# A change to a kernel

A Trainium2 kernel in raw Bass. Each change is traced through the code before it is run; then its result is given, and at the end why.

## The inputs

From the reference program:

~~~python
D_MODEL = 1024
BATCH = 1
SEQ = 512
DEPTH = 1
DEC_BATCH = 8
DEC_SEQ = 4
PAST_LEN = 4096
PAGE_SIZE = 128
SB_HEADS = 8
SB_HEAD_DIM = 64
SB_WIDTH = SB_HEADS * SB_HEAD_DIM
SB_Q_BLOCK = 128
SB_BIAS_INIT = -6.0
HG_HEADS = 8
HG_DK = 64
HG_DV = 64
HG_WIDTH_K = HG_HEADS * HG_DK
HG_WIDTH_V = HG_HEADS * HG_DV
HG_CHUNK = 32
N_GROUPS = 4
EXPERTS_PER_GROUP = 8
N_EXPERTS = N_GROUPS * EXPERTS_PER_GROUP
TOP_K = 2
D_FF_EXPERT = 512
MOE_BLOCK = 64
RMS_EPS = 1e-6
D_IN = 3 * SB_WIDTH + 2 * HG_WIDTH_K + 2 * HG_WIDTH_V + 2 * D_MODEL
kernel_name = "hybrid_stickbreak_hgrn2_hmoe_step"
_drawn_inputs = setup_inputs
def setup_inputs(seed: int = 0) -> dict:
    key = jax.random.key(seed)
    ks = jax.random.split(key, 24)
    f32 = jnp.float32
    n_pages = PAST_LEN // PAGE_SIZE
    n_used = DEC_BATCH * n_pages
    n_pool = n_used + n_used // 4
    def nrm(k, shape, scale):
        return jax.random.normal(k, shape, f32) * scale
    return {
        "x_prompt": nrm(ks[0], (BATCH, SEQ, D_MODEL), 1.0),
        "x_sample": nrm(ks[1], (DEC_BATCH, DEC_SEQ, D_MODEL), 1.0),
        "cache_k": nrm(ks[2], (DEPTH, n_pool, PAGE_SIZE, SB_HEADS, SB_HEAD_DIM), 1.0),
        "cache_v": nrm(ks[3], (DEPTH, n_pool, PAGE_SIZE, SB_HEADS, SB_HEAD_DIM), 1.0),
        "page_table": jax.random.permutation(ks[4], n_pool)[:n_used].reshape(DEC_BATCH, n_pages).astype(jnp.int32),
        "state_hgrn": nrm(ks[5], (DEPTH, DEC_BATCH, HG_HEADS, HG_DK, HG_DV), 0.5),
        "norm1_w": 1.0 + nrm(ks[6], (DEPTH, D_MODEL), 0.01),
        "w_in": nrm(ks[7], (DEPTH, D_MODEL, D_IN), D_MODEL ** -0.5),
        "q_norm_w": 1.0 + nrm(ks[8], (DEPTH, SB_HEAD_DIM), 0.01),
        "k_norm_w": 1.0 + nrm(ks[9], (DEPTH, SB_HEAD_DIM), 0.01),
        "sb_bias": SB_BIAS_INIT + nrm(ks[23], (DEPTH, SB_HEADS), 0.1),
        "lb_logits": nrm(ks[10], (DEPTH + 1, HG_WIDTH_K), 0.1),
        "hg_norm_w": 1.0 + nrm(ks[11], (DEPTH, HG_DV), 0.01),
        "w_branch_a": nrm(ks[12], (DEPTH, SB_WIDTH, D_MODEL), SB_WIDTH ** -0.5),
        "w_branch_b": nrm(ks[13], (DEPTH, HG_WIDTH_V, D_MODEL), HG_WIDTH_V ** -0.5),
        "w_out": nrm(ks[14], (DEPTH, D_MODEL, D_MODEL), D_MODEL ** -0.5),
        "norm2_w": 1.0 + nrm(ks[15], (DEPTH, D_MODEL), 0.01),
        "w_group_router": nrm(ks[16], (DEPTH, D_MODEL, N_GROUPS), D_MODEL ** -0.5),
        "b_group_router": nrm(ks[17], (DEPTH, N_GROUPS), 0.01),
        "w_expert_router": nrm(ks[18], (DEPTH, D_MODEL, N_EXPERTS), D_MODEL ** -0.5),
        "b_expert_router": nrm(ks[19], (DEPTH, N_EXPERTS), 0.01),
        "w_gate_exp": nrm(ks[20], (DEPTH, N_EXPERTS, D_MODEL, D_FF_EXPERT), D_MODEL ** -0.5),
        "w_up_exp": nrm(ks[21], (DEPTH, N_EXPERTS, D_MODEL, D_FF_EXPERT), D_MODEL ** -0.5),
        "w_down_exp": nrm(ks[22], (DEPTH, N_EXPERTS, D_FF_EXPERT, D_MODEL), D_FF_EXPERT ** -0.5),
    }
def setup_inputs(seed=0):
    import zlib
    import numpy as np
    out = dict(_drawn_inputs(seed))
    spreads = {}
    factors = {'norm1_w': 2.885,
     'q_norm_w': 8.0,
     'k_norm_w': 5.229,
     'sb_bias': 13.775,
     'hg_norm_w': 7.348,
     'norm2_w': 3.977,
     'b_group_router': 41.04,
     'b_expert_router': 3.963}
    for name, (base, spread) in spreads.items():
        noise = np.random.default_rng([zlib.crc32(name.encode()), seed]).standard_normal(out[name].shape)
        drawn = base * np.exp(spread * noise) if base else spread * noise
        out[name] = jnp.asarray(drawn.astype(out[name].dtype))
    for name, factor in factors.items():
        out[name] = (out[name] * factor).astype(out[name].dtype)
    return out
~~~

## The kernel

This version passes the check below. Parts that the changes do not touch are left out, as marked.

~~~python
from contextlib import ExitStack
import concourse.bass as bass
from concourse import mybir
F32 = mybir.dt.float32
I32 = mybir.dt.int32
U32 = mybir.dt.uint32
ALU = mybir.AluOpType
ACT = mybir.ActivationFunctionType
AX_X = mybir.AxisListType.X
P = 128
D = 1024
KD = D // P
SEQ = 512
NB = 8
TQ = 4
TS = NB * TQ
T = SEQ + TS
TH = T // 2
NT = 5
ROWS = [P] * 4 + [TS]
H = 8
DH = 64
CT = H * DH // P
W = H * DH
PAGE = 128
NPAGES = 32
GP = 4
NGRP = NPAGES // GP
# ... lines 29 to 32 left out
FF = 512
FJ = FF // P
BLK = 64
# ... lines 36 to 39 left out
EPS = 1e-6
# ... lines 41 to 44 left out
class Chain:
# ... lines 46 to 50 left out
    def wait(self):
        self.eng.wait_ge(self.sem, self.base + self.n)
def hybrid_step(nc, a):
    ctx = ExitStack()
    with ctx:
        def sb(name, shape, dt=F32):
            return ctx.enter_context(nc.sbuf_tensor(name, shape, dt))
        signals = {}
        def S(name):
            if name not in signals:
                signals[name] = ctx.enter_context(nc.semaphore(name))
            return signals[name]
        ps = ctx.enter_context(nc.psum_tensor("ps", [P, 8, 512], F32))
        xg_dram = nc.dram_tensor("expert_rows", [NBLK * BLK, D], F32).ap()
        yg_dram = nc.dram_tensor("expert_outs", [NBLK * BLK, D], F32).ap()
        ident = sb("ident", [P, P])
        ones = sb("ones", [P, P])
        tri_ge = sb("tri_ge", [P, P])
        headones = sb("headones", [P, P])
# ... lines 70 to 74 left out
        sq_le = sb("sq_le", [TS, TS])
        sq_gt = sb("sq_gt", [TS, TS])
        new_m = sb("new_m", [TS, 256])
        new_neg = sb("new_neg", [TS, 256])
        in_b = sb("in_b", [TS, NB])
        w1c = sb("w1c", [P, KD])
        qkg = sb("qkg", [P, 3])
        bias8 = sb("bias8", [P, H])
        bias32 = sb("bias32", [P, 32])
        ss = sb("ss", [P, 8])
        rstd = sb("rstd", [P, 8])
        ss2 = sb("ss2", [P, 8])
        rstd2 = sb("rstd2", [P, 8])
        hT = sb("hT", [P, KD, T])
        osbT = sb("osbT", [P, CT, T])
        ybT = sb("ybT", [P, CT, T])
        ARENA = 40960
        arena = sb("arena", [P, ARENA])
        def carve(off, *dims):
            n = 1
            for d in dims:
                n *= d
            assert off + n <= ARENA, (off, dims)
            v = arena[:, off:off + n]
            if len(dims) == 2:
                v = v.rearrange("p (a b) -> p a b", a=dims[0])
            if len(dims) == 3:
                v = v.rearrange("p (a b c) -> p a b c", a=dims[0], b=dims[1])
            return v
        wring = carve(0, 3, KD, 512)
        qT = carve(12288, CT, T)
        kT = carve(14464, CT, T)
        vtok = carve(16640, NT, W)
        hqT = carve(19200, CT, T)
        ftok = carve(21376, NT, W)
        itok = carve(23936, NT, W)
        gT = carve(26496, CT, T)
        A0 = 28672
        xt = carve(A0, NT, D)
        kout = carve(A0 + 5120, NT, W)
        sq = carve(A0 + 7680, CT, T)
        rs = carve(A0 + 9856, CT, T)
        a_z = carve(A0, AZ)
        a_e = carve(A0 + 1280, AZ)
        a_ln = carve(A0 + 2560, AZ)
        a_t = carve(A0 + 3840, AZ)
        a_L = carve(A0 + 8960, AZ)
        a_A = carve(A0 + 5120, 2, AZ)
# ... lines 123 to 145 left out
        d_A = carve(D0 + 1792, 4, 128)
# ... lines 147 to 149 left out
        n_e = carve(D0 + 3072, 256)
        n_t = carve(D0 + 3328, 256)
        n_L = carve(D0 + 3584, 256)
# ... lines 153 to 185 stand in the diff
        x_tok = [a["x_prompt"][0, P * i:P * i + P, :] for i in range(4)] + [
            a["x_sample"].rearrange("b q d -> (b q) d")]
        w_in = a["w_in"][0].rearrange("(p k) n -> p k n", k=KD)
        w_br = [a[n][0].rearrange("(c p) n -> p c n", p=P) for n in ("w_branch_a", "w_branch_b")]
        CHUNKS = [("cols", qT), ("cols", kT), ("rows", vtok), ("cols", hqT), ("rows", ftok), ("rows", itok),
                  ("cols", gT)]
        JOBS = [(c, j) for c, (kind, _) in enumerate(CHUNKS) for j in range(4 if kind == "cols" else NT)]
# ... lines 193 to 199 stand in the diff
            return v.rearrange("p (a b) -> p a b", a=n)
        def diag3(off):
            return each(arena[:, off:off + 1536], 3)[:, :, 0:P]
# ... lines 203 to 226 left out
        def _(sp):
            for i in range(NT):
                sp.dma_start(xt[0:ROWS[i], i, :], x_tok[i]).then_inc(S("x_loaded"), 16)
            for c in range(len(CHUNKS)):
                if c >= 3:
                    sp.wait_ge(S("projected"), CHUNK_END[c - 3])
                sp.dma_start(wring[:, c % 3], w_in[:, :, 512 * c:512 * c + 512]).then_inc(S(f"w_in_{c % 3}"), 16)
                if c == 5:
# ... lines 235 to 239 left out
                    sp.wait_ge(S("k_rows"), NT)
# ... lines 241 to 246 left out
            st_in = a["state_hgrn"][0].rearrange("b (c e) k v -> e k b c v", e=2)
            st_out = a["new_hgrn_sample"][0].rearrange("b (c e) k v -> e k b c v", e=2)
            for e in range(2):
# ... lines 250 to 255 stand in the diff
                sp.dma_start(p_out[e], state[64 * e:64 * e + 64, 0, :, 64 * e:64 * e + 64]
                             ).then_inc(S("states_stored"), 16)
            sp.wait_ge(S("sample_states"), NB)
            for e in range(2):
                for b in range(NB):
                    sp.dma_start(st_out[e, :, b], state0[64 * e:64 * e + 64, b, :, 64 * e:64 * e + 64]
# ... lines 262 to 293 stand in the diff
                sp.dma_start(xg[0:BLK, u, :], xg_dram[bass.ds(n * BLK, BLK), :]).then_inc(S(f"rows_{u}"), 16)
            def expert_weights(n, u, e):
                late = not (isinstance(n, int) and n < 2)
                if late:
                    sp.wait_ge(S("gate_up"), n - 1)
                sp.dma_start(wgv[u], a["w_gate_exp"][0, bass.ds(e, 1)].rearrange("a (p k) f -> (a p) k f", k=KD)
                             ).then_inc(S(f"w_gate_exp_{u}"), 16)
                sp.dma_start(wuv[u], a["w_up_exp"][0, bass.ds(e, 1)].rearrange("a (p k) f -> (a p) k f", k=KD)
                             ).then_inc(S(f"w_up_exp_{u}"), 16)
                if not (isinstance(n, int) and n == 0):
                    expert_rows(n, u)
                if late:
# ... lines 306 to 314 stand in the diff
            expert_weights(1, 1, 1)
            with sp.Fori(1, NE // 2) as it:
# ... lines 317 to 320 left out
            with sp.Fori(0, NOVF) as i:
                e = sp.value_load(tab[0:1, bass.ds(i, 1)], min_val=0, max_val=NE - 1)
                with sp.If(i < novf):
# ... lines 324 to 330 left out
                    sp.dma_start(xg[0:BLK, 0, :], xg_dram[bass.ds((NE + i) * BLK, BLK), :]).then_inc(S("extra_loaded"), 16)
# ... lines 332 to 334 left out
            for i in range(NT):
                sp.wait_ge(S("y_rows"), i + 1)
                dst = a["y_prompt"][0, P * i:P * i + P, :] if i < 4 else a["y_sample"].rearrange("b q d -> (b q) d")
                sp.dma_start(dst, x2[0:ROWS[i], i, :]).then_inc(S("y_stored"), 16)
            sp.wait_ge(S("y_stored"), 16 * NT)
# ... lines 340 to 342 left out
        def _(pool):
            chain = Chain(pool, S("pool_chain"))
            def select(v, pattern, op, fill, base, cm):
                chain(nc.gpsimd.affine_select(out=v, in_=v, compare_op=op, fill=fill, base=base, pattern=pattern,
                                              channel_multiplier=cm))
            for t, v in ((ident, 0.0), (ones, 1.0), (tri_ge, 1.0), (headones, 1.0), (mask_lt, 1.0), (neg_lt, 0.0),
                         (tri_le, 1.0), (chk_le, 1.0), (chk_gt, 1.0), (sq_le, 1.0), (sq_gt, 1.0), (new_m, 1.0),
                         (new_neg, 0.0), (in_b, 1.0)):
                chain(nc.gpsimd.memset(t[:, :], v))
            chain(nc.gpsimd.memset(flat(ybT), 0.0))
            chain.wait()
            select(ident[:, :], [[-1, P]], ALU.not_equal, 1.0, 0, 1)
            select(tri_ge[:, :], [[-1, P]], ALU.is_ge, 0.0, 0, 1)
# ... lines 356 to 368 left out
            chain.wait()
# ... lines 370 to 378 left out
            chain.wait()
# ... lines 380 to 382 left out
            pool.dma_start(xg_dram[0:full * P, :].rearrange("(n p) d -> p n d", p=P),
                           flat(ybT)[:, 0:D].unsqueeze(1).to_broadcast([P, full, D])).then_inc(S("rows_zeroed"), 16)
# ... lines 385 to 390 left out
            nc.gpsimd.memset(arena[:, 0:8192], 0.0).then_inc(S("states_zero"), 1)
            pool.wait_ge(S("x2"), 1)
            chain(nc.gpsimd.iota(gcol_i, pattern=[[1, NG], [0, EG]], base=0, channel_multiplier=0))
            chain(nc.gpsimd.iota(ecol_i, pattern=[[1, NE]], base=0, channel_multiplier=0))
            chain.wait()
# ... lines 396 to 399 left out
            for i in range(NT):
                for k in range(2):
                    pool.indirect_dma_start(
                        out=xg_dram, out_offset=bass.IndirectOffsetOnAxis(
                            ap=slot_i[0:ROWS[i], 2 * i + k:2 * i + k + 1].bitcast(U32), axis=0),
                        in_=h2[0:ROWS[i], i, :], in_offset=None).then_inc(S("h2_scattered"), 16)
# ... lines 406 to 421 left out
        def _(pe):
            mm = nc.tensor.matmul
            turn = nc.tensor.transpose
            pe.wait_ge(S("constants"), 1)
            for i, r in enumerate(ROWS):
                pe.wait_ge(S("x_normed"), i + 1)
                for kk in range(2):
                    n = 2 * i + kk
                    if n >= 4:
                        pe.wait_ge(S("hT"), n - 3)
                    for c in range(4):
                        cols = xt[0:r, i, :].rearrange("p (m k) -> p k m", k=KD)[:, 4 * kk + c, :]
                        last = turn(ps[:, 4 + n % 4, P * c:P * c + r], cols, ident[0:r, 0:r])
                    last.then_inc(S("x_turned"), 1)
            pe.wait_ge(S("hT"), 2 * NT)
            def project(n):
                c, j = JOBS[n]
                bank = 4 + 2 * (n % 2)
# ... lines 440 to 443 left out
                for k in range(KD):
# ... lines 445 to 448 left out
                    else:
                        last = mm(ps[0:ROWS[j], bank, :], hT[:, k, P * j:P * j + ROWS[j]], wring[:, c % 3, k, :],
                                  start=k == 0, stop=k == KD - 1)
                last.then_inc(S("projected"), 1)
            def head_sums(m):
                pe.wait_ge(S("squares"), m + 1)
                for c in range(CT):
                    if m or c >= 2:
                        pe.wait_ge(S("mean_squares"), 4 * m + max(c - 1, 0))
                    for hf in range(2):
                        last = mm(ps[:, 2 * (c % 2) + hf, 0:TH], headones[:, :], sq[:, c, TH * hf:TH * hf + TH],
                                  start=True, stop=True)
                    last.then_inc(S("head_sums"), 1)
            for n in range(4):
                project(n)
            for n in range(4, 8):
                project(n)
            head_sums(0)
            for n in range(8, QKV):
                project(n)
            head_sums(1)
            pe.wait_ge(S("heads_normed"), 2)
            for i, r in enumerate(ROWS):
                if i >= 4:
                    pe.wait_ge(S("k_rows"), i - 3)
                for c in range(CT):
                    last = turn(ps[0:r, i % 4, P * c:P * c + P], kT[:, c, P * i:P * i + r], ident[:, :])
                last.then_inc(S("k_turned_rows"), 1)
            def attn_scores(h):
                if h:
                    pe.wait_ge(S("attn_args"), h)
                else:
                    pe.wait_ge(S("k_rows"), NT)
# ... lines 482 to 487 left out
            def attn_remain(h):
                pe.wait_ge(S("attn_losses"), h + 1)
                for s in (0, 1, 3, 2):
                    o = SB_OFF[s]
                    bank, c0 = o // 512, o % 512
# ... lines 493 to 594 left out
            mm(ps[0:TS, 5, 0:256], tri_ge[0:TS, 0:TS], n_L[0:TS, :], start=True, stop=True).then_inc(S("new_products"), 1)
            pe.wait_ge(S("new_act"), 4)
            for c in range(CT):
                last = mm(ps[:, 6, 64 * c:64 * c + 64], vtok[0:TS, 4, P * c:P * c + P],
                          n_e[0:TS, 64 * c:64 * c + 64], start=True, stop=True)
            last.then_inc(S("new_products"), 1)
# ... lines 601 to 611 stand in the diff
                if j == 0:
                    pe.wait_ge(S("kT_act"), 2 * n + 2)
                    pe.wait_ge(S("kT_dve"), 2 * n + 2)
                    if not isinstance(n, int) or n >= 2:
# ... lines 616 to 621 left out
            def page_remains(b, g):
                n = b * NGRP + g
                pe.wait_ge(S("page_sums"), n + 1)
                mm(ps[:, 4 + g % 2, 128:256], tri_ge[:, :], d_L[:, g % 2, :], start=True, stop=False)
                mm(ps[:, 4 + g % 2, 128:256], ones[:, :], d_R[:, g % 4, :], start=False, stop=True
                   ).then_inc(S("page_remains"), 1)
# ... lines 628 to 640 stand in the diff
            def turn_values(b):
                pe.wait_ge(S("values_out"), b + 1)
                pe.sem_inc(S("pe_passed"), 1)
                for c in range(CT):
                    last = turn(ps[:, 7, 32 * c:32 * c + 32], d_o[0:32, P * c:P * c + P], ident[0:32, 0:32])
                last.then_inc(S("values_turned"), 1)
            def before(b, g, lag):
                return (b, g - lag) if g >= lag else (b - 1, g - lag + NGRP)
            def decode_steps(b):
                for g in range(NGRP):
                    if g == 4 and not isinstance(b, int):
                        turn_values(b - 1)
                    for j in range(GP):
                        if j == 3 and (g >= 2 or not isinstance(b, int)):
                            page_remains(*before(b, g, 2))
                        turn_keys(b, g, j)
                        for lag, part in ((1, page_scores), (3, page_values)):
                            if g >= lag or not isinstance(b, int):
                                part(*before(b, g, lag), j)
            pe.wait_ge(S("mean_squares"), 3 * CT)
            decode_steps(0)
            with pe.Fori(1, NB) as b:
                decode_steps(b)
            page_remains(NB - 1, NGRP - 2)
            for j in range(GP):
                page_scores(NB - 1, NGRP - 1, j)
                page_values(NB - 1, NGRP - 3, j)
            page_remains(NB - 1, NGRP - 1)
# ... lines 669 to 672 left out
            pe.wait_ge(S("w_branches"), 32)
            pe.wait_ge(S("decoded"), NB)
            for m in range(KD):
                for e in range(4):
                    n = 4 * m + e
# ... lines 678 to 703 stand in the diff
            for i, r in enumerate(ROWS):
                pe.wait_ge(S("h2"), i + 1)
                if i:
                    pe.wait_ge(S("h2_cols"), i)
                for k in range(KD):
                    cols = h2[0:r, i, :].rearrange("p (m k) -> p k m", k=KD)[:, k, :]
# ... lines 710 to 717 left out
            pe.wait_ge(S("chosen"), NT)
# ... lines 719 to 731 left out
            mm(ps[:, 4, 0:NOVF], ones[0:NE, :], r_ind[0:NE, :], start=True, stop=True).then_inc(S("list_sums"), 1)
            def rows_to_cols(n, u):
# ... lines 734 to 737 left out
                for k in range(KD):
                    cols = xg[0:BLK, u, :].rearrange("p (m k) -> p k m", k=KD)[:, k, :]
# ... lines 740 to 743 left out
            def gate_up(n, u):
# ... lines 745 to 747 left out
                for e, wv in enumerate((wgv[u], wuv[u])):
                    pe.wait_ge(S(f"{('w_gate_exp', 'w_up_exp')[e]}_{u}"), rows_count(n, u))
# ... lines 750 to 752 left out
            def turn_hidden(n, u):
                pe.wait_ge(S("hidden"), n + 1)
                pe.sem_inc(S("pe_passed"), 1)
                cols = m_hr[0:BLK, u, :].rearrange("p (m j) -> p j m", j=FJ)
# ... lines 757 to 787 left out
            with pe.Fori(0, NOVF) as i:
                with pe.If(i < novf):
                    pe.wait_ge(S("extra_loaded"), (i + 1) * 64)
                    pe.sem_inc(S("pe_passed"), 1)
                    for k in range(KD):
                        cols = xg[0:BLK, 0, :].rearrange("p (m k) -> p k m", k=KD)[:, k, :]
# ... lines 794 to 802 left out
                    cols = m_hr[0:BLK, 0, :].rearrange("p (m j) -> p j m", j=FJ)
# ... lines 804 to 816 left out
        def _(act):
            fn = nc.scalar.activation
# ... lines 819 to 826 left out
            act.wait_ge(S("x_loaded"), 16 * NT)
            for i, r in enumerate(ROWS):
                if i:
                    act.wait_ge(S("row_squares"), i)
                fn(kout_flat[0:r, 0:D], xt[0:r, i, :], ACT.Square, accum_out=ss[0:r, i:i + 1]).then_inc(S("row_squares"), 1)
            act.wait_ge(S("row_inverses"), 1)
            fn(rstd[:, 0:NT], rstd[:, 0:NT], ACT.Sqrt).then_inc(S("row_scales"), 1)
            def projection_out(n):
                c, j = JOBS[n]
                kind, dst = CHUNKS[c]
                bank = 4 + 2 * (n % 2)
                act.wait_ge(S("projected"), n + 1)
                if kind == "cols":
                    fn(each(dst[:, j, :], 2), ps[:, bank:bank + 2, 0:TH], ACT.Copy).then_inc(S("projection_out"), 1)
                else:
                    r = ROWS[j]
                    fn(dst[0:r, j, :], ps[0:r, bank, :], ACT.Copy).then_inc(S("projection_out"), 1)
            def head_roots(m):
                act.wait_ge(S("head_inverses"), m + 1)
                fn(flat(rs), flat(rs), ACT.Sqrt).then_inc(S("head_scales"), 1)
            for n in range(8):
                projection_out(n)
            head_roots(0)
            for n in range(8, QKV):
                projection_out(n)
            head_roots(1)
            n = QKV
            for h in range(H):
# ... lines 855 to 858 left out
                fn(a_z, ps_attn, ACT.Identity, scale=SCALE, bias=bias8[:, h:h + 1]).then_inc(S("attn_z"), 1)
                act.wait_ge(S("attn_z"), h + 1)
                fn(a_e, a_z, ACT.Abs).then_inc(S("attn_softplus"), 1)
                act.wait_ge(S("attn_softplus"), 3 * h + 1)
                fn(a_e, a_e, ACT.Exp, scale=-1.0).then_inc(S("attn_softplus"), 1)
                act.wait_ge(S("attn_softplus"), 3 * h + 2)
                fn(a_ln, a_e, ACT.Ln, bias=1.0).then_inc(S("attn_softplus"), 1)
# ... lines 866 to 874 left out
                fn(a_A[:, h % 2, :], a_z, ACT.Exp).then_inc(S("attn_weights"), 1)
# ... lines 876 to 881 left out
            fn(lbr[:, :, :], lbr[:, :, :], ACT.Exp).then_inc(S("lb_exp"), 1)
            act.wait_ge(S("projection_out"), len(JOBS))
            for i, r in enumerate(ROWS):
                fn(ftok[0:r, i, :], ftok[0:r, i, :], ACT.Exp, scale=-1.0).then_inc(S("f_exp"), 1)
            for i, r in enumerate(ROWS):
                act.wait_ge(S("f"), i + 1)
                fn(ftok[0:r, i, :], ftok[0:r, i, :], ACT.Ln).then_inc(S("log_f"), 1)
                act.wait_ge(S("decay_sums"), i + 1)
                fn(g_e[:, 0:CT * r], ps[:, 0, 0:CT * r], ACT.Exp).then_inc(S("decays"), 1)
                fn(g_en[:, 0:CT * r], ps[:, 0, 0:CT * r], ACT.Exp, scale=-1.0).then_inc(S("decays"), 1)
                fn(g_e2[0:r, :], ps[0:r, 1, :], ACT.Exp).then_inc(S("decays"), 1)
            act.wait_ge(S("decayed"), 3 * NT)
            fn(flat(hqT), flat(gT), ACT.Sigmoid).then_inc(S("g_sigmoid"), 1)
            head_roots(2)
            act.wait_ge(S("new_rows"), 1)
            fn(n_e[0:TS, :], n_z[0:TS, :], ACT.Abs).then_inc(S("new_act"), 1)
            act.wait_ge(S("new_act"), 1)
            fn(n_e[0:TS, :], n_e[0:TS, :], ACT.Exp, scale=-1.0).then_inc(S("new_act"), 1)
            act.wait_ge(S("new_act"), 2)
            fn(n_s[0:TS, :], n_e[0:TS, :], ACT.Ln, bias=1.0).then_inc(S("new_act"), 1)
            act.wait_ge(S("new_rows"), 3)
            fn(n_e[0:TS, :], n_z[0:TS, :], ACT.Exp).then_inc(S("new_act"), 1)
            def turned_out(b, g):
                n = b * NGRP + g
                for j in range(2):
                    act.wait_ge(S("page_turned"), 4 * n + j + 1)
                    if not isinstance(n, int) or n >= 2:
                        act.wait_ge(S("page_scores"), n - 1)
                    fn(d_kt[:, g % 2, j, :], ps[:, j, :], ACT.Copy).then_inc(S("kT_act"), 1)
            def softplus_parts(b, g):
                n = b * NGRP + g
                act.wait_ge(S("page_z"), n + 1)
                fn(d_e[:, g % 2, :], d_z[:, g % 2, :], ACT.Abs).then_inc(S("page_softplus"), 1)
                act.wait_ge(S("page_softplus"), 3 * n + 1)
                fn(d_e[:, g % 2, :], d_e[:, g % 2, :], ACT.Exp, scale=-1.0).then_inc(S("page_softplus"), 1)
                act.wait_ge(S("page_softplus"), 3 * n + 2)
                fn(d_ln[:, g % 2, :], d_e[:, g % 2, :], ACT.Ln, bias=1.0).then_inc(S("page_softplus"), 1)
# ... lines 919 to 924 left out
            def before(b, g, lag):
                return (b, g - lag) if g >= lag else (b - 1, g - lag + NGRP)
# ... lines 927 to 961 left out
            for i, r in enumerate(ROWS):
# ... lines 963 to 966 left out
                fn(r_e2[0:r, :], r_gap[0:r, :], ACT.Exp).then_inc(S("expert_ratio"), 1)
            def slot_count(n, u):
                return 16 * (n // 2 + 1) if isinstance(n, int) else 16 + (n - u) * 8
            def silu(n, u):
# ... lines 971 to 973 left out
                fn(m_s[0:BLK, u, :], ps[0:BLK, 1 + 2 * u, :], ACT.Silu).then_inc(S("silu"), 1)
            def y_out(n, u):
# ... lines 976 to 978 left out
                fn(m_y[0:BLK, u, 0:512], ps[0:BLK, 5, :], ACT.Copy).then_inc(S("y_act"), 1)
                act.wait_ge(S("y_act"), n + 1)
                act.wait_ge(S("y_dve"), n + 1)
                act.dma_start(yg_dram[bass.ds(n * BLK, BLK), :], m_y[0:BLK, u, :]).then_inc(S(f"out_stored_{u}"), 16)
# ... lines 983 to 994 left out
            with act.Fori(0, NOVF) as i:
                with act.If(i < novf):
                    act.wait_ge(S("extra_products"), extra_stage(i, 2))
                    fn(m_s[0:BLK, 0, :], ps[0:BLK, 1, :], ACT.Silu).then_inc(S("extra_act"), 1)
                    act.wait_ge(S("extra_products"), extra_stage(i, 4))
                    act.wait_ge(S("extra_stored"), i * 16 + 16)
                    fn(m_y[0:BLK, 0, 0:512], ps[0:BLK, 5, :], ACT.Copy).then_inc(S("extra_act"), 1)
                    act.wait_ge(S("extra_act"), 2 * i + 2)
                    act.wait_ge(S("extra_dve"), 4 * i + 4)
                    act.dma_start(yg_dram[bass.ds((NE + i) * BLK, BLK), :], m_y[0:BLK, 0, :]).then_inc(S("extra_stored"), 16)
# ... lines 1005 to 1008 left out
        def _(dve):
            v = nc.vector
            chain = Chain(dve, S("vector_chain"))
            stt = v.scalar_tensor_tensor
            def over(m, r, n, k):
                return m[0:r, 0:k].unsqueeze(1).to_broadcast([r, n, k])
            dve.wait_ge(S("row_squares"), NT)
            chain(v.tensor_scalar(rstd[:, 0:NT], ss[:, 0:NT], 1.0 / D, EPS, ALU.mult, ALU.add))
            chain.wait()
            v.reciprocal(rstd[:, 0:NT], rstd[:, 0:NT]).then_inc(S("row_inverses"), 1)
# ... lines 1019 to 1023 left out
            for i, r in enumerate(ROWS):
                for kk in range(2):
                    n = 2 * i + kk
                    dve.wait_ge(S("x_turned"), n + 1)
                    v.tensor_tensor(hT[:, 4 * kk:4 * kk + 4, P * i:P * i + r], each(ps[:, 4 + n % 4, :], 4)[:, :, 0:r],
                                    w1c[:, 4 * kk:4 * kk + 4].unsqueeze(2).to_broadcast([P, 4, r]), ALU.mult
                                    ).then_inc(S("hT"), 1)
            def head_norm(m, xT):
                if m:
                    dve.wait_ge(S("head_sums"), 4 * m)
                v.tensor_tensor(flat(sq), flat(xT), flat(xT), ALU.mult).then_inc(S("squares"), 1)
                for c in range(CT):
                    dve.wait_ge(S("head_sums"), 4 * m + c + 1)
                    v.tensor_scalar(each(rs[:, c, :], 2), ps[:, 2 * (c % 2):2 * (c % 2) + 2, 0:TH], 1.0 / DH, EPS,
                                    ALU.mult, ALU.add).then_inc(S("mean_squares"), 1)
                dve.wait_ge(S("mean_squares"), 4 * m + 4)
                v.reciprocal(flat(rs), flat(rs)).then_inc(S("head_inverses"), 1)
                dve.wait_ge(S("head_scales"), m + 1)
                stt(out=flat(xT), in0=flat(xT), scalar=qkg[:, m:m + 1], in1=flat(rs), op0=ALU.mult, op1=ALU.mult
                    ).then_inc(S("heads_normed"), 1)
            dve.wait_ge(S("projection_out"), 4)
            head_norm(0, qT)
            dve.wait_ge(S("projection_out"), 8)
            dve.wait_ge(S("heads_normed"), 1)
            head_norm(1, kT)
            for i, r in enumerate(ROWS):
                dve.wait_ge(S("k_turned_rows"), i + 1)
                v.tensor_copy(kout[0:r, i, :], ps[0:r, i % 4, :]).then_inc(S("k_rows"), 1)
            def softplus(z, e, ln, t, L):
                chain(v.tensor_scalar(t, e, 1.0, -1.0, ALU.add, ALU.add))
                chain.wait()
# ... lines 1055 to 1058 left out
            for h in range(H):
# ... lines 1060 to 1063 left out
                chain.wait()
                chain(v.tensor_tensor(a_L, a_L, a_t, ALU.add))
                chain.wait()
# ... lines 1067 to 1070 left out
                chain.wait()
# ... lines 1072 to 1078 left out
            chain.wait()
# ... lines 1080 to 1083 left out
            chain.wait()
            chain(v.reciprocal(oml, oml))
            chain.wait()
            chain(v.tensor_tensor(lb, lbr[:, 0, :], oml, ALU.mult))
            chain.wait()
# ... lines 1089 to 1093 left out
            def forget(i):
# ... lines 1095 to 1097 left out
                chain.wait()
                chain(v.tensor_scalar(f, f, 1.0, None, ALU.add))
                chain.wait()
                chain(v.reciprocal(f, f))
                chain.wait()
                chain(v.tensor_tensor(f, f, oml[0:r, :], ALU.mult))
                chain.wait()
                chain(v.tensor_tensor(f, f, lb[0:r, :], ALU.add))
                chain.wait()
# ... lines 1107 to 1117 left out
            for i, r in enumerate(ROWS):
# ... lines 1119 to 1122 left out
                cols = slice(P * i, P * i + r)
                v.tensor_tensor(qd[:, :, 0:r], hqT[:, :, cols], each(g_e[:, 0:CT * r], CT), ALU.mult).then_inc(S("decayed"), 1)
# ... lines 1125 to 1141 left out
                v.tensor_copy(ybT[:, :, cols], each(ps[:, 1, 0:CT * r], CT)).then_inc(S("o_read"), 1) if i else (
                    dve.wait_ge(S("rows_zeroed"), 48),
                    v.tensor_copy(ybT[:, :, cols], each(ps[:, 1, 0:CT * r], CT)).then_inc(S("o_read"), 1))
# ... lines 1145 to 1148 left out
            dve.wait_ge(S("o_read"), NT)
            head_norm(2, ybT)
            dve.wait_ge(S("g_sigmoid"), 1)
            chain(v.tensor_tensor(flat(gT), flat(gT), flat(hqT), ALU.mult))
            chain.wait()
            dve.wait_ge(S("heads_normed"), 3)
            v.tensor_tensor(flat(ybT), flat(ybT), flat(gT), ALU.mult).then_inc(S("yb"), 1)
            dve.wait_ge(S("states_stored"), 16 * (2 + 2 * NB))
            chain(v.memset(flat(qblk), 0.0))
            chain(v.memset(flat(carry0), 0.0))
            chain.wait()
            for e in range(2):
# ... lines 1161 to 1176 left out
            chain.wait()
            chain(v.tensor_tensor(n_L[0:TS, :], n_L[0:TS, :], n_t[0:TS, :], ALU.add))
            chain.wait()
# ... lines 1180 to 1186 left out
            chain.wait()
            v.tensor_tensor(n_z[0:TS, :], n_z[0:TS, :], new_neg[:, :], ALU.add).then_inc(S("new_rows"), 1)
            dve.wait_ge(S("new_products"), 3)
            v.tensor_copy(flat(obase), ps[:, 6, 0:256]).then_inc(S("new_rows"), 1)
            dve.wait_ge(S("new_rows"), 4)
            def turned_out(b, g):
                n = b * NGRP + g
                for j in range(2, GP):
                    dve.wait_ge(S("page_turned"), 4 * n + j + 1)
# ... lines 1196 to 1198 left out
            def losses(b, g):
# ... lines 1200 to 1213 left out
                chain.wait()
                chain(v.tensor_tensor(L, L, t, ALU.add))
                chain.wait()
                R = d_R[:, g % 4, :]
                for j in range(GP - 1):
                    add = v.tensor_tensor(R[:, 32 * j + 32:32 * j + 64], R[:, 32 * j:32 * j + 32], L[:, 32 * j:32 * j + 32],
                                          ALU.add)
                    if j < GP - 2:
                        chain(add)
                        chain.wait()
# ... lines 1224 to 1235 left out
            def decoded(b):
# ... lines 1237 to 1244 left out
            def before(b, g, lag):
                return (b, g - lag) if g >= lag else (b - 1, g - lag + NGRP)
# ... lines 1247 to 1447 left out
    for name, shape in _OUTS:
# ... lines 1449 to 1452 left out
~~~

## The check

Each version is built for the chip and then run in the instruction-level simulator with its race detector on. The run must end, and the outputs must be finite and agree with the reference within bounds. A version can fail by a data race, a semaphore race, a deadlock, NaN or inf, wrong values, a read of memory that it has not written, or a refusal by the build. The simulator fills memory that was never written with NaN and refuses most reads of bytes that still belong to an earlier tile.

## Change 1, to the kernel above

~~~diff
--- before.py
+++ after.py
@@ -153,33 +153,33 @@
         carry0 = carve(D0 + 3840, NB, 32)
         n_s = carve(D0 + 4096, 256)
         d_o = carve(D0 + 4352, 512)
-        vring = carve(16384, NGRP, GP, 512)
-        kring = carve(32768, 4, GP, 512)
-        gw = carve(0, 2, KD, 512)
-        wab = carve(8192, 2, CT, D)
-        mrg = carve(16384, KD, T)
-        m_sa = carve(20736, 2, T)
-        m_sb = carve(21824, 2, T)
-        x2 = carve(22912, NT, D)
-        wo = carve(0, KD, D)
-        h2 = carve(8192, NT, D)
-        h2T = carve(13312, 2, KD, P)
-        w2r = carve(15360, D)
-        wr = carve(20736, KD, 36)
-        sqj = carve(13312, D)
-        we = [carve(28672, 3, 4096), carve(0, 3, 4096)]
-        M0 = 12288
+        vring = carve(17664, 4, GP, 512)
+        kring = carve(36864, 2, GP, 512)
+        mrg = carve(0, KD, T)
+        m_sa = carve(4352, 2, T)
+        m_sb = carve(5440, 2, T)
+        wab = [carve(9472, CT, D), carve(13568, CT, D)]
+        x2 = carve(17664, NT, D)
+        gw = [[carve(25856 + 4096 * i + 2048 * e, KD, 256) for e in range(2)] for i in range(2)]
+        WO_PARTS = [(22784, 3), (34048, 4), (6528, 1)]
+        wo = [arena[:, o + D * k:o + D * k + D] for o, n in WO_PARTS for k in range(n)]
+        h2 = carve(12288, NT, D)
+        h2T = carve(25856, 2, KD, P)
+        w2r = carve(27904, D)
+        wr = carve(28928, KD, 36)
+        sqj = carve(29216, D)
+        M0 = 22784
         xg = carve(M0, 2, D)
         xgT = carve(M0 + 2048, 2, KD, BLK)
         m_s = carve(M0 + 3072, 2, FF)
         m_hr = carve(M0 + 4096, 2, FF)
         m_h = carve(M0 + 5120, 2, FJ, BLK)
         m_y = carve(M0 + 5632, 2, D)
-        wgv = [w[:, 0, :].rearrange("p (k f) -> p k f", k=KD) for w in we]
-        wuv = [w[:, 1, :].rearrange("p (k f) -> p k f", k=KD) for w in we]
-        wdv = [w[:, 2, :].rearrange("p (k f) -> p k f", k=FJ) for w in we]
+        wgv = [carve(0, KD, FF), carve(12288, KD, FF)]
+        wuv = [carve(4096, KD, FF), carve(30464, KD, FF)]
+        wdv = [carve(8192, FJ, D), carve(34560, FJ, D)]
         yg = carve(0, 4, D)
-        route = carve(21056, 1536)
+        route = carve(38656, 1536)
         tab = sb("tab", [P, 32], I32)
         slot_i = sb("slot_i", [P, 2 * NT], I32)
         wts = sb("wts", [P, 2 * NT])
@@ -193,7 +193,7 @@
         CHUNK_END = [max(n for n, (c, _) in enumerate(JOBS) if c == cc) + 1 for cc in range(len(CHUNKS))]
         QKV = CHUNK_END[2]
         KV_BANK = [5, 6, 7, 0]
-        GATE_CHUNKS = [7, 9, 8, 10]
+        GATE_AT = [7 * 512, 9 * 512]
         def flat(v):
             return v.rearrange("p a b -> p (a b)")
         def each(v, n):
@@ -250,6 +250,29 @@
                 for b in range(NB):
                     sp.dma_start(state0[64 * e:64 * e + 64, b, :, 64 * e:64 * e + 64],
                                  st_in[e, :, b]).then_inc(S("states_loaded"), 16)
+            def page_of(b, g, j):
+                return sp.value_load(a["page_table"][bass.ds(b, 1), NPAGES - 1 - GP * g - j:NPAGES - GP * g - j],
+                                     min_val=0, max_val=a["cache_k"].shape[1] - 1)
+            def key_loads(b, g):
+                n = b * NGRP + g
+                for j in range(GP):
+                    page = page_of(b, g, j)
+                    if not (isinstance(n, int) and n < 2):
+                        sp.wait_ge(S("page_turned"), GP * (n - 2) + j + 1)
+                    sp.dma_start(kring[:, g % 2, j, :], a["cache_k"][0, bass.ds(page, 1)].rearrange("a s h d -> (a s) (h d)")
+                                 ).then_inc(S(f"cache_k_{g % 2}"), 16)
+            def value_loads(b, g):
+                n = b * NGRP + g
+                pages = [page_of(b, g, j) for j in range(GP)]
+                if not (isinstance(n, int) and n < 4):
+                    sp.wait_ge(S("values_summed"), n - 3)
+                for j, page in enumerate(pages):
+                    sp.dma_start(vring[:, g % 4, j, :], a["cache_v"][0, bass.ds(page, 1)].rearrange("a s h d -> (a s) (h d)")
+                                 ).then_inc(S(f"cache_v_{g % 4}"), 16)
+            def before(b, g, lag):
+                return (b, g - lag) if g >= lag else (b - 1, g - lag + NGRP)
+            for g in range(2):
+                key_loads(0, g)
             sp.wait_ge(S("chunk_states"), 16)
             p_out = a["new_hgrn_prompt"][0, 0].rearrange("(c e) k v -> e k c v", e=2)
             for e in range(2):
@@ -262,32 +285,34 @@
                                  ).then_inc(S("states_stored"), 16)
             sp.wait_ge(S("yb"), 1)
             sp.wait_ge(S("new_rows"), 4)
-            def page_loads(b, g):
-                n = b * NGRP + g
-                pages = [sp.value_load(a["page_table"][bass.ds(b, 1), NPAGES - 1 - GP * g - j:NPAGES - GP * g - j],
-                                       min_val=0, max_val=a["cache_k"].shape[1] - 1) for j in range(GP)]
-                for what, ring, slot, free, lag, per in (("cache_k", kring, g % 4, "page_turned", 4, GP),
-                                                         ("cache_v", vring, g, "values_summed", NGRP, 1)):
-                    if not (isinstance(n, int) and n < lag):
-                        sp.wait_ge(S(free), (n - lag + 1) * per)
-                    for j, page in enumerate(pages):
-                        sp.dma_start(ring[:, slot, j, :],
-                                     a[what][0, bass.ds(page, 1)].rearrange("a s h d -> (a s) (h d)")
-                                     ).then_inc(S(f"{what}_{slot}"), 16)
-            for g in range(NGRP):
-                page_loads(0, g)
+            for g in range(2, NGRP):
+                value_loads(0, g - 2)
+                key_loads(0, g)
+            for e in range(2):
+                sp.dma_start(wab[e], w_br[e]).then_inc(S("w_branches"), 16)
+            def gate_loads(q):
+                for e in range(2):
+                    c0 = GATE_AT[e] + 256 * q
+                    sp.dma_start(gw[q % 2][e], w_in[:, :, c0:c0 + 256]).then_inc(S(f"w_gate_{q % 2}"), 16)
+            for q in range(2):
+                gate_loads(q)
             with sp.Fori(1, NB) as b:
                 for g in range(NGRP):
-                    page_loads(b, g)
-            sp.wait_ge(S("decoded"), NB)
-            for e in range(2):
-                sp.dma_start(wab[:, e], w_br[e]).then_inc(S("w_branches"), 16)
-            for n, c in enumerate(GATE_CHUNKS):
-                if n >= 2:
-                    sp.wait_ge(S("branch_products"), 16)
-                sp.dma_start(gw[:, n % 2], w_in[:, :, 512 * c:512 * c + 512]).then_inc(S(f"w_gate_{n % 2}"), 16)
+                    value_loads(*before(b, g, 2))
+                    key_loads(b, g)
+            for g in (NGRP - 2, NGRP - 1):
+                value_loads(NB - 1, g)
+            sp.wait_ge(S("values_summed"), NB * NGRP)
             for i in range(NT):
                 sp.dma_start(x2[0:ROWS[i], i, :], x_tok[i]).then_inc(S("x_again"), 16)
+            w_out = a["w_out"][0].rearrange("(k p) n -> p k n", p=P)
+            k = 0
+            for o, n in WO_PARTS:
+                sp.dma_start(each(arena[:, o:o + D * n], n), w_out[:, k:k + n]).then_inc(S("w_out"), 16)
+                k += n
+            for q in range(2, KD // 2):
+                sp.wait_ge(S("branch_products"), 8 * (q - 1))
+                gate_loads(q)
             def expert_rows(n, u):
                 if not (isinstance(n, int) and n < 2):
                     sp.wait_ge(S("rows_turned"), n - 1)
@@ -306,9 +331,8 @@
                     sp.wait_ge(S("down"), n - 1)
                 sp.dma_start(wdv[u], a["w_down_exp"][0, bass.ds(e, 1)].rearrange("a (p j) d -> (a p) j d", j=FJ)
                              ).then_inc(S(f"w_down_exp_{u}"), 16)
+            sp.wait_ge(S("mixed"), NT)
             expert_weights(0, 0, 0)
-            sp.wait_ge(S("branch_products"), 32)
-            sp.dma_start(wo[:, :, :], a["w_out"][0].rearrange("(k p) n -> p k n", p=P)).then_inc(S("w_out"), 16)
             sp.wait_ge(S("h2_scattered"), 32 * NT)
             sp.wait_ge(S("logits"), NT)
             expert_rows(0, 0)
@@ -601,11 +625,11 @@
             def turn_keys(b, g, j):
                 n = b * NGRP + g
                 if j == 0:
-                    pe.wait_ge(S(f"cache_k_{g % 4}"), (b * 2 + g // 4 + 1) * 16 * GP)
+                    pe.wait_ge(S(f"cache_k_{g % 2}"), (b * 4 + g // 2 + 1) * 16 * GP)
                 if g or not isinstance(b, int):
                     pe.wait_ge(S("kT_act" if j < 2 else "kT_dve"), 2 * n - 1 + j % 2)
                 for c in range(CT):
-                    last = turn(ps[:, j, P * c:P * c + P], kring[:, g % 4, j, P * c:P * c + P], ident[:, :])
+                    last = turn(ps[:, j, P * c:P * c + P], kring[:, g % 2, j, P * c:P * c + P], ident[:, :])
                 last.then_inc(S("page_turned"), 1)
             def page_scores(b, g, j):
                 n = b * NGRP + g
@@ -628,13 +652,13 @@
             def page_values(b, g, j):
                 n = b * NGRP + g
                 if j == 0:
-                    pe.wait_ge(S(f"cache_v_{g}"), (b + 1) * 16 * GP)
+                    pe.wait_ge(S(f"cache_v_{g % 4}"), (b * 2 + g // 4 + 1) * 16 * GP)
                     pe.wait_ge(S("page_weights"), n + 1)
                     if g == 0 and isinstance(b, int) and b == 0:
                         pe.wait_ge(S("new_rows"), 4)
                     elif g == 0:
                         pe.wait_ge(S("values_out"), b)
-                last = mm(ps[0:32, 6, :], d_A[:, g % 4, 32 * j:32 * j + 32], vring[:, g, j, :],
+                last = mm(ps[0:32, 6, :], d_A[:, g % 4, 32 * j:32 * j + 32], vring[:, g % 4, j, :],
                           start=g == 0 and j == 0, stop=g == NGRP - 1 and j == GP - 1)
                 if j == GP - 1:
                     last.then_inc(S("values_summed"), 1)
@@ -678,26 +702,26 @@
                     bank = 2 * (n % 4)
                     if m:
                         pe.wait_ge(S("gates_read" if e < 2 else "branches_read"), 2 * m - 1 + e % 2)
-                    if e < 2 and m % 4 == 0:
-                        pe.wait_ge(S(f"w_gate_{e}"), 16 * (m // 4 + 1))
+                    if e == 0 and m % 2 == 0:
+                        pe.wait_ge(S(f"w_gate_{m // 2 % 2}"), 32 * (m // 4 + 1))
                     for k in range(KD if e < 2 else CT):
                         for hf in range(2):
                             cols = slice(TH * hf, TH * hf + TH)
                             if e < 2:
-                                last = mm(ps[:, bank + hf, 0:TH], gw[:, e, k, P * (m % 4):P * (m % 4) + P], hT[:, k, cols],
+                                last = mm(ps[:, bank + hf, 0:TH], gw[m // 2 % 2][e][:, k, P * (m % 2):P * (m % 2) + P], hT[:, k, cols],
                                           start=k == 0, stop=k == KD - 1)
                             else:
-                                last = mm(ps[:, bank + hf, 0:TH], wab[:, e - 2, k, P * m:P * m + P],
+                                last = mm(ps[:, bank + hf, 0:TH], wab[e - 2][:, k, P * m:P * m + P],
                                           (osbT, ybT)[e - 2][:, k, cols], start=k == 0, stop=k == CT - 1)
                     last.then_inc(S("branch_products"), 1)
             pe.wait_ge(S("merged"), KD)
-            pe.wait_ge(S("w_out"), 16)
+            pe.wait_ge(S("w_out"), 16 * len(WO_PARTS))
             for i, r in enumerate(ROWS):
                 if i >= 2:
                     pe.wait_ge(S("x2"), i - 1)
                 for k in range(KD):
                     for hf in range(2):
-                        last = mm(ps[0:r, 2 * (i % 2) + hf, :], mrg[:, k, P * i:P * i + r], wo[:, k, 512 * hf:512 * hf + 512],
+                        last = mm(ps[0:r, 2 * (i % 2) + hf, :], mrg[:, k, P * i:P * i + r], wo[k][:, 512 * hf:512 * hf + 512],
                                   start=k == 0, stop=k == KD - 1)
                 last.then_inc(S("mixed"), 1)
             pe.wait_ge(S("w_router"), 32)
~~~

### Trace

1. The diff, in order.
   - Carves: `vring` shrinks to 4 slots at 17664. `kring` shrinks to 2 slots at 36864. `mrg`, `m_sa`, `m_sb`, `wab`, `x2`, `gw`, `wo`, `h2`, the expert tiles and `route` move.
   - `GATE_CHUNKS` becomes `GATE_AT`, with gate weights in 256-column parts.
   - sp: `page_of`, `key_loads`, `value_loads` and `before` are added. `key_loads(0, 0)` and `key_loads(0, 1)` go ahead of `sp.wait_ge(S("chunk_states"), 16)`.
   - sp: `page_loads` is removed; branch and gate loads move into decode; `x2` and `w_out` loads are regrouped.
   - sp: expert weights now follow `mixed`.
   - pe: `turn_keys`, `page_values`, the gate products and the `wo` products get new slots and counts.

2. Spans in arena words (T = 544, CT = 4, NT = 5).
   - Decode: `vring` 17664..25856, `kring` 36864..40960 with slot 0 at 36864..38912 and slot 1 at 38912..40960.
   - Merge: `mrg` 0..4352, `m_sa` to 5440, `m_sb` to 6528, `wab` 9472..17664, `x2` 17664..22784, `gw` 25856..34048.
   - `wo` takes 22784..25856, 34048..38144 and 6528..7552. That is 3 + 4 + 1 = 8 blocks, matching KD.
   - Every carve ends within 40960. The arena tensor itself does not grow, so no space question arises.

3. Key ring counts. Group n = 8b + g uses slot g % 2, four DMAs of 16, so 64 a group. At n = 0 pe waits `(0 + 0 + 1) * 64` = 64; at b = 1, g = 0 it waits `(4 + 0 + 1) * 64` = 320, the fifth use of slot 0; at b = 7, g = 7 it waits `(28 + 3 + 1) * 64` = 2048, the 32nd. Reuse waits for `page_turned` at 4(n - 2) + j + 1, the turn of the same j two groups back. The counts agree.

4. Value ring. Slot g % 4, two uses per b: b = 0, g = 4 waits 128; b = 7, g = 7 waits 16 * 64 = 1024. `values_summed` at n - 3 frees group n - 4. Could sp and pe block each other? sp issues `value_loads` for n - 2, then `key_loads` for n. The value load needs n - 5 groups summed, and pe sums group n - 3 during the turns of n. The key load needs turns of n - 2, which pe reaches with values up to n - 5. No cycle.

5. Gate counts. `gate_loads(q)` adds 32 to `w_gate_{q % 2}`. At m = 0 pe waits 32 on slot 0, at m = 2 it waits 32 on slot 1, at m = 4 it waits 64 on slot 0, at m = 6 it waits 64 on slot 1. Reloading q = 2 waits `branch_products` 8, which is m = 0 and 1 with four increments each; q = 3 waits 16. The slots are free by then. `w_out` gets three DMAs, and pe waits 48. `w_branches` still reaches 32.

6. Does `wab` at 9472..17664 hit decode scratch or live tiles? The last printed scratch tile ends at D0 + 4864. D0 is among omitted lines, so that edge is not decided here. `qT` (12288..14464), `kT` (14464..16640) and `vtok` from 16640 lie under `wab`, whose load follows `sp.wait_ge(S("yb"), 1)` and `sp.wait_ge(S("new_rows"), 4)`. The DVE's final `new_rows` copy follows `new_products` 3, the product that reads `vtok`. For those visible readers this closes.

7. The moved key loads. What else lives at 36864..40960, and is it finished by then? From the unchanged carves with A0 = 28672:
   - `sq = carve(A0 + 7680, CT, T)` covers 36352..38528.
   - `rs = carve(A0 + 9856, CT, T)` covers 38528..40704.

   So `kring` slot 0 shares 36864..38528 with `sq` and 38528..38912 with `rs`; slot 1 shares 38912..40704 with `rs`.

8. Last users of `sq` and `rs`. The DVE runs `dve.wait_ge(S("o_read"), NT)` and then `head_norm(2, ybT)`. That writes `flat(sq)`, writes `rs` per c, and runs the reciprocal on `rs`; ACT runs `head_roots(2)`, a Sqrt in place over `flat(rs)`; the DVE then reads `rs` into `ybT`. Only after the product with `gT` does `yb` go up. These accesses therefore belong to the window before `yb`.

9. When are the first keys issued? On sp, the `state0` loads are followed directly by `for g in range(2): key_loads(0, g)`. With b = 0, n is 0 and 1, integers under 2, so the `page_turned` wait is skipped; the only preceding step is the `value_load` of the page number. The `chunk_states` wait comes after, and so does the `yb` wait. Formerly every page load stood behind `yb` and `new_rows` 4, so the move drops that guard for these eight DMAs.

10. Could an earlier wait on sp stand in for `yb`? Some sp lines before `st_in` are omitted. But `states_stored`, `chunk_states` and `yb` waits are all still ahead on sp, and the prompt and sample states are produced by the same recurrence whose outputs feed `o_read`, which precedes `head_norm(2)`. The sample rows need `state0`, whose loads are issued immediately before the keys. So `head_norm(2)` cannot have finished by then.

11. Could the other direction hold, with the DVE waiting for the keys? The printed waits before `head_norm(2)` writes are `o_read` and `head_sums`; none names `cache_k_0` or `cache_k_1`. The first wait on those is pe's in `turn_keys`, during decode, after `mean_squares` 12. The Trainium skill's DMA page states that a DMA's data is known to have landed only once its full completion increment arrives, so queue placement supplies nothing. The writes of `kring` by DMA and of `sq` and `rs` by DVE and ACT are unordered.

12. Effect: if the keys land first, the squares and roots overwrite pages 0 to 7 of sample 0; if later, norm inputs may be overwritten. Both would also damage values, but the detector has the unordered write pair first.

13. The rest in brief. `expert_weights(0, 0, 0)` now waits `mixed` NT, so `mrg` and the first `wo` blocks have been read before 0..12288 is rewritten. `x2` waits for all 64 `values_summed`, so `vring` is free under it. New matmul operands remain SBUF slices with 128 stationary columns and PSUM outputs of 272 or 512 columns.

14. Ranking: the unordered overlap of the early `kring` loads with `sq` and `rs` stands on every schedule, ahead of any wrong result it causes. Forecast: a data race during the third head norm.

Verdict before the run: it fails with a data race (chance of passing: 4 in 100).

### Result

The version failed with a data race.

~~~text
RaceCondition: Single-core race (core 0)
WRITE(arena) without proper synchronization with prior op WRITE(arena) that updates cache_k_0 to 16, but this WRITE only waited on cache_k_0 >= 0. The prior op is SDMA packets on HWDGE queue of SP (qSPDynamicHW) engines 0,1,2,3,4,5,6,7,8,9,10,11,12,13,14,15 (#32 on engine 0).
Prior Instruction I-109 :  SP DMACopy out=[dt.float32@arena_set+36864:[[40960, 128], [1, 512]], R64[SP_bcreg0_lo:SP_bcreg0_hi]] in=[dt.float32@in_cache_k_set:R[SP_tmp_107][[512, 128], [1, 512]], R64[SP_bcreg0_lo:SP_bcreg0_hi]] queue=qSPDynamicHW mode=Copy oob_is_err=True cce_op=AluOpType.bypass single_packet=False ant_dge_precooked=True  update:S[cache_k_0]+=16
Current Instruction I-7472 : DVE TensorTensor wait:S[head_sums]>=8 out=[dt.float32@arena_set+36352:[[40960, 128], [1, 2176]]] in=[dt.float32@ybT_set:[[2176, 128], [1, 2176]], dt.float32@ybT_set:[[2176, 128], [1, 2176]]] op=AluOpType.mult  update:S[squares]++1
~~~

## Trying a fix

Steps 7 to 9 found it. I-109 is `key_loads(0, 0)` writing page `j` = 0 at 36864; I-7472 is the `flat(sq)` product of `head_norm(2, ybT)`, 36352..38528, waiting only on `head_sums` 8. The hoisted loads must again follow `yb` and `new_rows` 4.

~~~diff
--- before.py
+++ after.py
@@ -272,6 +272,4 @@
             def before(b, g, lag):
                 return (b, g - lag) if g >= lag else (b - 1, g - lag + NGRP)
-            for g in range(2):
-                key_loads(0, g)
             sp.wait_ge(S("chunk_states"), 16)
             p_out = a["new_hgrn_prompt"][0, 0].rearrange("(c e) k v -> e k c v", e=2)
@@ -286,4 +284,6 @@
             sp.wait_ge(S("yb"), 1)
             sp.wait_ge(S("new_rows"), 4)
+            for g in range(2):
+                key_loads(0, g)
             for g in range(2, NGRP):
                 value_loads(0, g - 2)
~~~

`yb` rises after the last uses of `sq` and `rs` in the third head norm, so both key slots are free when the eight DMAs issue. Ring counts and their order stay as they were, and nothing before `new_rows` 4 needs keys. The main risk is a hidden second fault: `wab` or the last `wo` block may meet decode scratch whose carves, and `D0`, are left out. The otherwise consistent spans and counts make a pass likely. Chance of passing: 86 in 100.

The patched version failed with a data race.

~~~text
RaceCondition: Single-core race (core 0)
WRITE(arena) without proper synchronization with prior op READ(arena) which is DVE instruction #1205, but this WRITE is only synchronized with DVE instructions through #1203. The current op is SDMA packets on HWDGE queue of SP (qSPDynamicHW) engines 0,1,2,3,4,5,6,7,8,9,10,11,12,13,14,15 (#575 on engine 0).
Prior Instruction I-8214 : DVE TensorTensor wait:S[values_turned]>=8 out=[dt.float32@osbT_set+540:[[2176, 64], [544, 4], [1, 4]]] in=[dt.float32@ps_set+3584:[[4096, 64], [40, 4], [1, 4]], dt.float32@arena_set+6712:[[40960, 64], [64, 4], [1, 4]]] op=AluOpType.add 
[cut]
~~~

### A second try, on top of the first

The first try cured the key-ring race; a race it hid now shows. I-8214, an add into `osbT` at 540 (token 512 + 4 * 7, so sample 7), waits for `values_turned` 8 and reads arena 6712. The message is cut before the current instruction; of the printed SP loads at that stage, only the third `WO_PARTS` block, 6528..7552, covers 6712. Its DMA follows `sp.wait_ge(S("values_summed"), NB * NGRP)`. That count is raised by the last value product, before `turn_values` and the DVE's add for sample 7. The change replaced the old wait for `decoded` NB and let `w_out` into words still read then. The repair must order the `w_out` loads after that add. `decoded` NB likely does, since it formerly guarded `gw` at 0..8192, over 6712. The `x2` loads at 17664..22784 only replace ring slots and can stay.

~~~diff
--- before.py
+++ after.py
@@ -306,4 +306,5 @@
             for i in range(NT):
                 sp.dma_start(x2[0:ROWS[i], i, :], x_tok[i]).then_inc(S("x_again"), 16)
+            sp.wait_ge(S("decoded"), NB)
             w_out = a["w_out"][0].rearrange("(k p) n -> p k n", p=P)
             k = 0
~~~

With `decoded` at NB, the last sample's add has read 6712 before any `w_out` packet is issued. The DVE reaches that count without needing a later SP load, and the gate parts for q = 0 and 1 are already queued, so no cycle appears. Counts and spans do not change. The remaining risk is a later fault not yet reached, in the moved merge, router or expert tiles, whose users are partly left out. Chance of passing: 86 in 100.

The patched version passed the check.

The moved key loads were run alone in the first try, which got past the key race and met the second one. The `decoded` wait was run together with that move, and the patched version was not run on a chip. They cure the races but over-order. The two early key groups lose their head start, and "must again follow" is too strong for `new_rows` 4: `yb` already covers the named overlap. All three `WO_PARTS` blocks wait for `decoded`, though just the third covers 6712. That `decoded` follows the add was a guess at left-out lines, and that the racing write is the third block is inferred from the printed spans, since the message is cut before it.

## Why change 1 failed

Writes to arena words that another engine last used need a wait that follows that use. For the key slots it was the `yb` wait, behind which the kernel before the change held every page load.

The second fault breaks the same rule: a count raised by PE's last value product does not order a later DVE read. The old `decoded` wait protected those words.

A chip would be harmed (not run): the DMA page makes the completion semaphore the ordering an author has, and squares written over landed keys corrupt the scores.

The trace in hindsight. Steps 7 to 9 decided the first fault: the overlap, the third norm's late use, and the skipped wait. The second was missed: step 2 lists 6528..7552 for `wo`, but step 6 asks about decode scratch for `wab` alone, and no step asks what the dropped `decoded` wait had guarded.

False details. Step 12: "pages 0 to 7"; the index `NPAGES - 1 - GP * g - j` gives entries 31 down to 24. Step 13: "first `wo` blocks"; the block under 0..12288 is the last, 6528..7552. Step 13 also says "128 stationary columns", but `page_values` uses 32 from `d_A`, and its "PSUM outputs of 272 or 512 columns" leaves out the turns in `turn_keys`, which write 128 each. Step 7's list is incomplete: `a_L = carve(A0 + 8960, AZ)` starts at 37632, inside `kring` slot 0; no message reports a race on it.

Step 10's recurrence argument rests on left-out lines; the message settles that the third norm came unordered after the key DMA. Step 6's doubt about D0: the patched version still loads `wab` during decode and passed, so no race was found there, though the value of D0 is not shown.

To carry over. When loads into a shared arena move ahead of a wait, list every tile under their destination, including scratch reused by a later call of the same helper, and find the wait that ordered its last use.
